# A change to a kernel

A Trainium2 kernel in Tile. Each change is traced through the code before it is run; then its result is given, and at the end why.

## The inputs

From the reference program:

~~~python
D_MODEL = 1024
BATCH = 1
SEQ = 512
DEPTH = 1
N_HEADS = 16
N_KV_HEADS = 2
GROUP = N_HEADS // N_KV_HEADS
HEAD_DIM = 64
WINDOW = 128
BLOCK = 128
ATTN_SCALE = 1.0 / math.sqrt(HEAD_DIM)
NEG_INF = -1e30
POOL_WINDOWS = (2, 4, 8, 16)
N_POOL_GROUPS = len(POOL_WINDOWS)
POOL_GROUP = 128
POOL_W = N_POOL_GROUPS * POOL_GROUP
Q_W = N_HEADS * HEAD_DIM
KV_W = N_KV_HEADS * HEAD_DIM
IN_W = Q_W + 2 * KV_W + POOL_W + 2 * D_MODEL
SPLITS = (Q_W, Q_W + KV_W, Q_W + 2 * KV_W, Q_W + 2 * KV_W + POOL_W, Q_W + 2 * KV_W + POOL_W + D_MODEL)
PEER_HEADS = 8
N_KEYS = 128
N_EXPERTS = N_KEYS * N_KEYS
D_KEY = 256
D_HALF = D_KEY // 2
PEER_TOPK = 16
PEER_CHUNK = 128
EPS = 1e-5
MIX_WIDTH = D_MODEL
ATTN_WIDTH = MIX_WIDTH // 2
ATTN_HEADS = ATTN_WIDTH // HEAD_DIM
SGU_WIDTH = MIX_WIDTH - ATTN_WIDTH
SGU_GROUP_DIM = 64
SGU_GROUPS = SGU_WIDTH // SGU_GROUP_DIM
SGU_CHUNK = 128
DILATED_PATTERNS = ((128, 1), (512, 4), (2048, 16))
BLOCK_Q = 128
ROPE_THETA = 500000.0
def setup_inputs(seed=0):
    out = dict(first_inputs(seed))
    for name, value in second_inputs(seed + 1).items():
        if name != "x":
            out[name + "_2"] = value
    return out
def setup_inputs(seed=0):
    import zlib
    import numpy as np
    out = dict(_drawn_inputs(seed))
    spreads = {}
    factors = {'attn_sinks': 5.386, 'sgu_ln_gain_2': 6.123, 'sgu_ln_bias_2': 33.727}
    for name, (base, spread) in spreads.items():
        noise = np.random.default_rng([zlib.crc32(name.encode()), seed]).standard_normal(out[name].shape)
        drawn = base * np.exp(spread * noise) if base else spread * noise
        out[name] = __import__('jax').numpy.asarray(drawn.astype(out[name].dtype))
    for name, factor in factors.items():
        out[name] = (out[name] * factor).astype(out[name].dtype)
    return out
~~~

## The kernel

This version passes the check below. Parts that the changes do not touch are left out, as marked.

~~~python
from contextlib import ExitStack
import numpy as np
import concourse.bass as bass
import concourse.tile as tile
from concourse import mybir
from concourse._compat import with_exitstack
F32 = mybir.dt.float32
F32R = mybir.dt.float32r
BF16 = mybir.dt.bfloat16
I32 = mybir.dt.int32
U32 = mybir.dt.uint32
AF = mybir.ActivationFunctionType
OP = mybir.AluOpType
AX = mybir.AxisListType
PSUM = bass.MemoryType.PSUM
S = 512
D = 1024
NT = S // 128
ND = D // 128
NEG = -1e30
NPARK = 68
NLEAD = 3
PARKED = [n for n in range(NLEAD, 128)
          if (n + 1 - NLEAD) * NPARK // (128 - NLEAD) > (n - NLEAD) * NPARK // (128 - NLEAD)]
PARKS = ((), (2, 1), (2, 2), (2, 1))
GATH = (0, 1, 3, 3)
RATE = (0.74, 2.6)
DECODE = {(1, 1): 0, (1, 4): 2, (2, 3): 3}
ON_DVE = ((), (0, 2), (0, 1, 2), (0, 1, 2))
INV_FREQ = [1.0, 0.1939227432012558, 0.03760603070259094, 0.007292664609849453,
            0.0014142135623842478, 0.00027424818836152554, 5.3182957344688475e-05, 1.0313385246263351e-05]
TWO_PI = [6.28125, 0.0019378662109375, -2.562999725341797e-06, 3.968374517882012e-09]
PI_LO = 3.1415925
def row_bcast(ap, n):
    return bass.AP(tensor=ap.tensor, offset=ap.offset, ap=[[0, 128], [1, n]])
@with_exitstack
def body(ctx: ExitStack, tc: tile.TileContext, A: dict, out: bass.AP):
    nc = tc.nc
    V, SC, PE, GP, SY = nc.vector, nc.scalar, nc.tensor, nc.gpsimd, nc.sync
    const = ctx.enter_context(tc.tile_pool(name="const", bufs=1, reuse_waits="tile"))
    sm = ctx.enter_context(tc.tile_pool(name="sm", bufs=8, reuse_waits="tile"))
    ident = const.tile([128, 128], F32, name="ident")
    b_in = const.tile([128, 30], F32, name="b_in")
    pool_scale = const.tile([128, 4], F32, name="pool_scale")
    eps = const.tile([128, 2], F32, name="eps")
    V.memset(eps[:, 0:1], 1e-5)
    V.memset(eps[:, 1:2], 1e-6)
    def sqrt_ahead(after):
        w = sm.tile([128, 1], F32, name="warm", bufs=1)
        SC.activation(w, after, AF.Square)
        SC.activation(w, w, AF.Sqrt)
    sqrt_ahead(eps[:, 0:1])
    gn = ctx.enter_context(tc.tile_pool(name="gn", bufs=2, reuse_waits="tile"))
    def gain(name):
        g = gn.tile([128, D], F32, name="gain", tag="gain")
        SY.dma_start(g, row_bcast(A[name], D))
        return g
    def f(ap):
        return ap.bitcast(F32)
    def rstd_newton(var, which):
        w = sm.tile([128, 4], F32, name="nw")
        x, y, a, r = [w[:, k:k + 1] for k in range(4)]
        V.tensor_scalar(x, var, (1e-5, 1e-6)[which], None, op0=OP.add)
        V.tensor_scalar(a.bitcast(U32), x.bitcast(U32), 1, None, op0=OP.logical_shift_right)
        V.tensor_scalar(y.bitcast(U32), a.bitcast(U32), -1.0, 1597463007.0, op0=OP.mult, op1=OP.add)
        for c in (-3.0, -12.0, -768.0):
            V.scalar_tensor_tensor(a, x, y, y, op0=OP.mult, op1=OP.mult)
            V.scalar_tensor_tensor(y, a, c, y, op0=OP.add, op1=OP.mult)
        V.tensor_scalar(r, y, -1.0 / 8192.0, None, op0=OP.mult)
        return r
    def rstd_of(ss, n, which):
        sd = sm.tile([128, 1], F32, name="sd")
        SC.activation(sd, ss, AF.Sqrt, bias=eps[:, which:which + 1], scale=1.0 / n)
        r = sm.tile([128, 1], F32, name="rs")
        V.reciprocal(r, sd)
        return r
    def sumsq(junk_pool, x, n, scale=1.0):
        junk = junk_pool.tile([128, n], BF16, name="junk", tag="junk", bufs=1)
        ss = sm.tile([128, 1], F32, name="ss")
        SC.activation(junk, x, AF.Square, scale=scale, accum_out=ss)
        return ss
    def first_half(junk_pool, y):
        ss = sumsq(junk_pool, y, 512)
        b = sm.tile([128, 1], F32, name="half")
        V.tensor_scalar(b, ss, 1.0 / D, 1e-6, op0=OP.mult, op1=OP.add)
        return b
    def rstd_halves(junk_pool, b, y):
        ss = sumsq(junk_pool, y, 512)
        sd = sm.tile([128, 1], F32, name="sd")
        SC.activation(sd, ss, AF.Sqrt, bias=b, scale=1.0 / D)
        r = sm.tile([128, 1], F32, name="rs")
        V.reciprocal(r, sd)
        return r
    def split_psum(ps, hi, lo, scale=None):
        if scale is None:
            SC.activation(hi, ps, AF.Copy)
            V.tensor_tensor(lo, ps, f(hi), op=OP.subtract)
        else:
            SC.activation(hi, ps, AF.Copy, scale=scale)
            V.scalar_tensor_tensor(lo, ps, scale, f(hi), op0=OP.mult, op1=OP.subtract)
    wps = []
    def wload(src, shape):
        pool = wps[-1]
        raw = pool.tile(shape, F32, name="wraw", tag="wraw", bufs=3)
        SY.dma_start(raw, src)
        hi = pool.tile(shape, F32R, name="whi", tag="whi")
        SC.activation(hi, raw, AF.Copy)
        lo = pool.tile(shape, F32R, name="wlo", tag="wlo")
        V.tensor_tensor(lo, raw, f(hi), op=OP.subtract)
        return hi, lo
    def mm3(ps, ah, al, bh, bl, start, stop):
        PE.matmul(ps, lhsT=ah, rhs=bh, start=start, stop=False)
        PE.matmul(ps, lhsT=ah, rhs=bl, start=False, stop=False)
        PE.matmul(ps, lhsT=al, rhs=bh, start=False, stop=stop)
    def to_feature(pst, xs_of, hi, lo, tiles=range(NT), nd=ND):
        for t in tiles:
            xs = xs_of(t)
            sl = slice(t * 128, (t + 1) * 128)
            for c in range(nd // 4):
                ps = pst.tile([128, 4, 128], F32, name="tr", tag="tr")
                for k in range(4):
                    d = 4 * c + k
                    PE.transpose(ps[:, k, :], xs[:, d * 128:(d + 1) * 128], ident)
                split_psum(ps, hi[:, 4 * c:4 * c + 4, sl], lo[:, 4 * c:4 * c + 4, sl])
    def fm_block(ps, wh, wl, xh, xl, nk):
        for k in range(nk):
            mm3(ps, wh[:, k, :], wl[:, k, :], xh[:, k, :], xl[:, k, :], k == 0, k == nk - 1)
    def halves(mm_pool, srcs, xh, xl, fill, parts=(0, 1)):
        ws = [wload(src, [128, ND, 128]) for src in srcs]
        pss = [mm_pool.tile([128, S], F32, name="mm", tag="mm") for _ in srcs]
        for part in parts:
            sl = slice(part * 256, part * 256 + 256)
            if part == parts[1]:
                fill()
            for (wh, wl), ps in zip(ws, pss):
                fm_block(ps[:, sl], wh, wl, xh[:, :, sl], xl[:, :, sl], ND)
        return pss
    def whole(x):
        return lambda k, sl: x[:, k, sl]
    def token_major(pools, wname, cols, nk, xh, xl, sink, lead=1, group=2, order=range(NT)):
        for n, c in enumerate(cols):
            pss = {t: p.tile([128, 512], F32, name="mm", tag="mm") for t, p in zip(order, pools)}
            kp0 = 0
            while kp0 < nk // 2:
                size = lead if n == 0 and kp0 == 0 else 1
                if kp0 + group >= nk // 2:
                    size = group
                kps = range(kp0, min(kp0 + size, nk // 2))
                ws = {kp: wload(A[wname][c, kp], [128, 2, 512]) for kp in kps}
                for t in order:
                    sl = slice(t * 128, (t + 1) * 128)
                    for kp in kps:
                        wh, wl = ws[kp]
                        for kk in range(2):
                            k = 2 * kp + kk
                            mm3(pss[t], xh(k, sl), xl(k, sl), wh[:, kk, :], wl[:, kk, :],
                                k == 0, k == nk - 1)
                    if kps[-1] == nk // 2 - 1:
                        sink(c, t, pss[t])
                kp0 = kps[-1] + 1
    with ExitStack() as st:
        wps.append(st.enter_context(tc.tile_pool(name="wpa", bufs=3, reuse_waits="tile")))
        ft = st.enter_context(tc.tile_pool(name="ft", bufs=1, reuse_waits="tile"))
        zq = st.enter_context(tc.tile_pool(name="zq", bufs=1, reuse_waits="tile"))
        sgp = st.enter_context(tc.tile_pool(name="sgp", bufs=1, reuse_waits="tile"))
        pmm = st.enter_context(tc.tile_pool(name="pmm", bufs=3, space=PSUM, reuse_waits="tile"))
        pst = st.enter_context(tc.tile_pool(name="pst", bufs=2, space=PSUM, reuse_waits="tile"))
        xh = ft.tile([128, ND, S], F32R, name="xh", tag="fh")
        xl = ft.tile([128, ND, S], F32R, name="xl", tag="fl")
        poh = zq.tile([128, 4, S], F32R, name="poh")
        pol = zq.tile([128, 4, S], F32R, name="pol")
        first = {}
        with ExitStack() as s1:
            wk = s1.enter_context(tc.tile_pool(name="wkn", bufs=2, reuse_waits="tile"))
            xts = []
            for t in range(NT):
                xt = wk.tile([128, D], F32, name="xt", bufs=4)
# ... lines 178 to 182 left out
            def xs_of(t):
                xt = xts[t]
                r = rstd_of(sumsq(wk, xt, D), D, 0)
                xs = wk.tile([128, D], F32, name="xs")
                V.scalar_tensor_tensor(xs, xt, r, g_mix, op0=OP.mult, op1=OP.mult)
                return xs
# ... lines 189 to 193 left out
        def zblock(blk):
            if blk in first:
                return first.pop(blk)
            wh, wl = wload(A["w_in"][blk], [128, ND, 128])
            ps = pmm.tile([128, S], F32, name="mm", tag="mm")
            fm_block(ps, wh, wl, xh, xl, ND)
            return ps
        with ExitStack() as s1:
            psc = s1.enter_context(tc.tile_pool(name="psc", bufs=1, space=PSUM, reuse_waits="tile"))
            zp = s1.enter_context(tc.tile_pool(name="zp", bufs=1, reuse_waits="tile"))
            mask = zp.tile([128, 256], F32, name="mask")
            SY.dma_start(mask, A["mask_swa"])
            sink = zp.tile([128, 16], F32, name="sink")
            SY.dma_start(sink, row_bcast(A["attn_sinks"], 16))
            recip = zp.tile([128, 4, 16], F32, name="recip")
            SY.dma_start(recip, A["pool_recip"])
            qs = [zp.tile([128, 8, S], F32R, name=f"qs{g}") for g in range(2)]
            kk = gn.tile([128, 2, S], F32R, name="kk", tag="gain")
            kl = gn.tile([128, 2, S], F32R, name="kl", tag="gain")
            own = (slice(0, 64), slice(64, 128))
            kT = zp.tile([128, S], F32, name="kT")
            vT = zp.tile([128, S], F32, name="vT")
            vtok = zp.tile([128, NT, 128], F32, name="vtok")
# ... lines 217 to 232 left out
            tps = pst.tile([128, 4, 128], F32, name="tr", tag="tr")
# ... lines 234 to 236 left out
            with ExitStack() as s2:
                wk = s2.enter_context(tc.tile_pool(name="wkp", bufs=2, reuse_waits="tile"))
                wgr = wk.tile([128, 4, 128], F32, name="wgr", bufs=1)
                SY.dma_start(wgr, A["w_pool_grp"])
                wgh = wk.tile([128, 4, 128], F32R, name="wgh", bufs=1)
                wgl = wk.tile([128, 4, 128], F32R, name="wgl", bufs=1)
                split_psum(wgr, wgh, wgl)
                for j in range(4):
                    ps = zblock(10 + j)
                    p = wk.tile([128, 16 + S], F32, name="pz")
# ... lines 247 to 249 left out
                    for lv in range(j + 1):
                        nx = wk.tile([128, 16 + S], F32, name="pw")
# ... lines 252 to 254 left out
                    ad = wk.tile([128, S], F32, name="pad", bufs=1)
# ... lines 256 to 258 left out
                    ah = wk.tile([128, S], F32R, name="pah", bufs=1)
                    al = wk.tile([128, S], F32R, name="pal", bufs=1)
                    split_psum(ad, ah, al)
                    ps = psc.tile([128, S], F32, name="sc", tag="sc", bufs=2)
                    mm3(ps, wgh[:, j, :], wgl[:, j, :], ah, al, True, True)
                    split_psum(ps, poh[:, j, :], pol[:, j, :], pool_scale[:, j:j + 1])
            att = s1.enter_context(tc.tile_pool(name="att", bufs=2, reuse_waits="tile"))
            oh = ft.tile([128, ND, S], F32R, name="oh")
            ol = ft.tile([128, ND, S], F32R, name="ol")
            for i in range(NT):
                nk = 1 if i == 0 else 2
                k0 = (i + 1 - nk) * 128
                o = att.tile([128, D], F32, name="otok", bufs=1)
                for g in range(2):
                    sl = slice(64 * g, 64 * g + 64)
                    mx = sm.tile([128, 8], F32, name="mx")
                    sb = att.tile([128, 8, 256], F32, name="sb")
                    for h in range(8):
                        if h % 2 == 0:
                            sp2 = psc.tile([128, 2, 256], F32, name="sc", tag="sc", bufs=2)
# ... lines 279 to 287 left out
                    m = sm.tile([128, 8], F32, name="m")
                    V.tensor_tensor(m, mx, sk, op=OP.max)
                    es = sm.tile([128, 8], F32, name="es")
                    V.tensor_tensor(es, sk, m, op=OP.subtract)
                    SC.activation(es, es, AF.Exp)
                    nm = sm.tile([128, 8], F32, name="nm")
                    V.tensor_scalar(nm, m, -1.0, None, op0=OP.mult)
                    sums = sm.tile([128, 8], F32, name="sums")
# ... lines 296 to 300 left out
                    po = psc.tile([128, 8, 64], F32, name="pv", tag="pv")
                    for hp in range(4):
                        tp = pst.tile([128, 4, 128], F32, name="tr", tag="tr")
                        pt = att.tile([128, 4, 128], F32, name="pt")
# ... lines 305 to 321 left out
                for c in range(2):
                    tp = pst.tile([128, 4, 128], F32, name="tr", tag="tr")
                    for k in range(4):
                        PE.transpose(tp[:, k, :], o[:, (4 * c + k) * 128:(4 * c + k + 1) * 128], ident)
                    split_psum(tp, oh[:, 4 * c:4 * c + 4, i * 128:(i + 1) * 128],
                               ol[:, 4 * c:4 * c + 4, i * 128:(i + 1) * 128])
            gates = []
            def gate(pool, c):
                for w in range(2):
                    blk = 14 + 8 * w + c
                    ps = zblock(blk)
                    s_ = pool.tile([128, S], F32, name=f"sg{w}{c}")
                    SC.activation(s_, ps, AF.Sigmoid, bias=b_in[:, blk:blk + 1])
                    gates.append(s_)
            for c in range(4):
                gate(sgp, c)
        resid = ctx.enter_context(tc.tile_pool(name="resid", bufs=1, side="right", reuse_waits="tile"))
        hres = resid.tile([128, NT, D], F32, name="hres")
        for t in range(NT):
            SY.dma_start(hres[:, t, :], A["x"][t * 128:(t + 1) * 128, :])
        with ExitStack() as s1:
            pmx = s1.enter_context(tc.tile_pool(name="pmx", bufs=2, space=PSUM, reuse_waits="tile"))
            sgq = s1.enter_context(tc.tile_pool(name="sgq", bufs=1, reuse_waits="tile"))
            for c in range(4, 8):
                gate(sgq, c)
            mh = ft.tile([128, ND, S], F32R, name="mh", tag="fh")
            ml = ft.tile([128, ND, S], F32R, name="ml", tag="fl")
            for c in range(8):
                sg = gates[2 * c:2 * c + 2]
                wh, wl = wload(A["w_attn_up"][c], [128, ND, 128])
                ps = pmm.tile([128, S], F32, name="mm", tag="mm")
# ... lines 353 to 355 left out
                ps = pmm.tile([128, S], F32, name="mm", tag="mm")
# ... lines 357 to 360 left out
            def to_h(c, t, ps):
                sl = slice(c * 512, (c + 1) * 512)
                V.tensor_tensor(hres[:, t, sl], hres[:, t, sl], ps, op=OP.add)
            sqrt_ahead(sg[0][:, 0:1])
            token_major([pmm] * 3 + [pmx], "w_o", range(2), ND, whole(mh), whole(ml), to_h)
    with ExitStack() as st:
        wp = st.enter_context(tc.tile_pool(name="wpb", bufs=4, reuse_waits="tile"))
        wps.append(wp)
        dram = st.enter_context(tc.tile_pool(name="dram", bufs=1, space=bass.MemoryType.DRAM))
        hp = st.enter_context(tc.tile_pool(name="hp", bufs=4, reuse_waits="tile"))
        gt = st.enter_context(tc.tile_pool(name="gt", bufs=4, reuse_waits="tile"))
        keep = st.enter_context(tc.tile_pool(name="keep", bufs=1, reuse_waits="tile"))
        psh = st.enter_context(tc.tile_pool(name="psh", bufs=2, space=PSUM, reuse_waits="tile"))
        TD = S - 128
        TG = 16
        NG = TD // TG
        wdr = dram.tile([NG, 128, 128, TG], F32, name="wdr")
        park = dram.tile([max(NPARK, 1), 128, TD], F32, name="park")
        gff = gain("g_ffn")
        io = keep.tile([128, 128], F32, name="io")
        SY.dma_start(io, row_bcast(A["iota"], 128))
        ix = keep.tile([128, 128], I32, name="ix")
        gw0 = keep.tile([128, 128], F32, name="gw0")
        ga = keep.tile([128, 128], F32, name="ga")
        xtok = keep.tile([128, D], F32, name="xtok")
        xh = keep.tile([128, ND, S], F32R, name="x2h")
        xl = keep.tile([128, ND, S], F32R, name="x2l")
        mix = ExitStack()
        pmm = mix.enter_context(tc.tile_pool(name="pmm2", bufs=2, space=PSUM, reuse_waits="tile"))
        with ExitStack() as s1:
            wk = s1.enter_context(tc.tile_pool(name="wk2", bufs=2, reuse_waits="tile"))
            pst = s1.enter_context(tc.tile_pool(name="pst2", bufs=2, space=PSUM, side="right", reuse_waits="tile"))
            def xs_of(t):
                xt = hres[:, t, :]
                r = rstd_of(sumsq(wk, xt, D), D, 0)
                xs = xtok if t == 0 else wk.tile([128, D], F32, name="xs")
                V.scalar_tensor_tensor(xs, xt, r, gff, op0=OP.mult, op1=OP.mult)
                return xs
            with tc.high_priority():
                to_feature(pst, xs_of, xh, xl, (0, 1))
            def rest():
                with tc.high_priority():
                    to_feature(pst, xs_of, xh, xl, (2, 3))
            first = halves(pmm, [A["w_query"][0], A["w_query"][1]], xh, xl, rest)
        def h_block(n):
            uh, ul = wload(A["u_cols"][n], [128, ND, 128])
            ps = psh.tile([128, TD], F32, name="hps", tag="hps")
            fm_block(ps, uh, ul, xh[:, :, 128:], xl[:, :, 128:], ND)
            hg = hp.tile([128, TD], F32, name="hg", tag="hg")
            SC.activation(hg, ps, AF.Gelu)
            return hg
        def park_blocks():
            for k, n in enumerate(PARKED):
                SY.dma_start(park[k], h_block(n))
                yield
        def gather_steps():
            a = ga
            for h in range(8):
                hs = slice(16 * h, 16 * h + 16)
                for s_ in range(16 * h, 16 * h + 16):
                    u = gt.tile([128, D], F32, name="gu", tag="gu")
# ... lines 422 to 425 left out
                    yield
                SC.activation(a[:, hs], a[:, hs], AF.Gelu)
                V.tensor_tensor(a[:, hs], a[:, hs], gw0[:, hs], op=OP.mult)
                for s_ in range(16 * h, 16 * h + 16):
                    v = gt.tile([128, D], F32, name="gv", tag="gu")
# ... lines 431 to 437 left out
        def spread(gen, n):
            for _ in range(n):
                next(gen, None)
        with mix as s1:
            rt = s1.enter_context(tc.tile_pool(name="rt", bufs=1, reuse_waits="tile"))
            psc = s1.enter_context(tc.tile_pool(name="psc2", bufs=2, space=PSUM, reuse_waits="tile"))
            psw = s1.enter_context(tc.tile_pool(name="psw", bufs=2, space=PSUM, reuse_waits="tile"))
            si = rt.tile([128, NT, 16, 16], U32, name="si")
            fv = rt.tile([128, NT, 8, 16], F32, name="fv")
            fi = rt.tile([128, NT, 8, 16], U32, name="fi")
            quick = ExitStack()
            rq = quick.enter_context(tc.tile_pool(name="rq", bufs=1, reuse_waits="tile"))
            sv = rq.tile([128, NT, 16, 16], F32, name="sv")
            def top16(vals, idx, src, work):
                V.max(vals[:, 0:8], src)
                V.max_index(idx[:, 0:8], vals[:, 0:8], src)
                V.match_replace(work, vals[:, 0:8], src, -3.0e38)
                V.max(vals[:, 8:16], work)
                V.max_index(idx[:, 8:16], vals[:, 8:16], work)
            for hp_ in range(16):
                if hp_ < len(first):
                    ps = first[hp_]
                else:
                    wh, wl = wload(A["w_query"][hp_], [128, ND, 128])
                    ps = pmm.tile([128, S], F32, name="mm", tag="mm")
                    fm_block(ps, wh, wl, xh, xl, ND)
                q2 = rq.tile([128, S], F32, name="q2", bufs=2)
                SC.activation(q2, ps, AF.Copy)
                sk = rq.tile([128, 128], F32, name="sk", bufs=2)
                SY.dma_start(sk, A["sub_keys"][hp_])
                ps = psc.tile([128, NT, 128], F32, name="sc", tag="sc")
                for t in range(NT):
                    PE.matmul(ps[:, t, :], lhsT=q2[:, t * 128:(t + 1) * 128], rhs=sk)
                sc = rq.tile([128, NT, 128], F32, name="rsc", bufs=3)
                SC.activation(sc, ps, AF.Copy)
                spread(parks, 1)
                for t in range(NT):
                    tmp = rq.tile([128, 128], F32, name="rtmp", bufs=2)
# ... lines 476 to 479 left out
                cand = rq.tile([128, NT, 112], F32, name="cand", bufs=2)
# ... lines 481 to 486 left out
                for t in range(NT):
                    ctmp = rq.tile([128, 112], F32, name="ctmp", bufs=2)
                    top16(fv[:, t, h, :], fi[:, t, h, :], cand[:, t, :], ctmp)
            def decode(t):
                sif = rt.tile([128, 16, 16], BF16, name="sif", bufs=2)
                V.tensor_copy(sif, si[:, t])
                fif = fi[:, t].rearrange("p h s -> p (h s)")
                over = rt.tile([128, 128], U32, name="over")
# ... lines 495 to 498 left out
                for w in range(2):
                    spread(parks, 1)
                    ab = rt.tile([128, 128], U32, name=f"ab{w}")
                    if w == 0:
                        V.tensor_scalar(ab, fif, 4, None, op0=OP.logical_shift_right)
                    else:
                        V.tensor_scalar(ab, fif, 15, None, op0=OP.bitwise_and)
                    abf = rt.tile([128, 128], F32, name=f"abf{w}")
                    V.tensor_copy(abf, ab)
                    eq = rt.tile([128, 8, 16, 16], BF16, name="eq", bufs=2)
# ... lines 509 to 515 left out
                    sl_ = rt.tile([128, 128], F32, name=f"sel{w}")
                    V.tensor_tensor(sl_, eqf[:, :, 0], eqf[:, :, 1], op=OP.add)
                    sel.append(sl_)
                gw = gw0 if t == 0 else rt.tile([128, 128], F32, name="gw")
                g3 = gw.rearrange("p (h s) -> p h s", h=8)
                V.tensor_tensor(g3, fv[:, t], fv[:, t, :, 0:1].to_broadcast([128, 8, 16]), op=OP.subtract)
                SC.activation(gw, gw, AF.Exp)
                gs = sm.tile([128, 8], F32, name="gs")
# ... lines 524 to 526 left out
                if t == 0:
                    ixf = rt.tile([128, 128], F32, name="ixf")
# ... lines 529 to 531 left out
                tp = psw.tile([128, 4, 128], F32, name="wps", tag="wps")
                for k, y in enumerate((sel[0], sel[1], gw)):
                    PE.transpose(tp[:, k, :], y, ident)
                sT = rt.tile([128, 3, 128], F32, name="sT", bufs=2)
                SC.activation(sT, tp[:, 0:3, :], AF.Copy)
                nT = rt.tile([128, 3, 128], F32, name="nT", bufs=2)
                SC.activation(nT, tp[:, 0:3, :], AF.Copy, scale=-1.0)
                return sT, nT
            def gate_matrix(t, q, sT, nT):
                stg = rw.tile([128, 128, TG], F32, name="stg", bufs=2)
                for c in range(TG // 8):
                    t8 = q * TG + 8 * c
                    oj = rw.tile([128, 8, 128], F32, name="oj", bufs=2)
                    V.tensor_tensor(oj, io[:, None, :].to_broadcast([128, 8, 128]),
                                    sT[:, 1, t8:t8 + 8, None].to_broadcast([128, 8, 128]), op=OP.is_equal)
                    for e in range(2):
                        pool, tag = ((psw, "wps"), (pmm, "mm"))[e]
                        ps = pool.tile([128, 4, 128], F32, name="wps", tag=tag)
                        for k in range(4):
                            tok = t8 + 4 * e + k
                            dve = k in ON_DVE[t]
                            og = rw.tile([128, 128], F32, name="og", tag="ogv" if dve else "oga", bufs=6)
                            if dve:
                                V.tensor_scalar(og, io, sT[:, 0, tok:tok + 1], sT[:, 2, tok:tok + 1],
                                                op0=OP.is_equal, op1=OP.mult)
                            else:
                                SC.activation(og, io, AF.Abs, bias=nT[:, 0, tok:tok + 1])
                                SC.activation(og, og, AF.Relu, scale=nT[:, 2, tok:tok + 1],
                                              bias=sT[:, 2, tok:tok + 1])
                            PE.matmul(ps[:, k, :], lhsT=oj[:, 4 * e + k, :], rhs=og)
                        o = 8 * c + 4 * e
                        SC.activation(stg[:, :, o:o + 4].rearrange("p i t -> p t i"), ps, AF.Copy)
                SY.dma_start(wdr[(t - 1) * (128 // TG) + q], stg)
                spread(parks, PARKS[t][q % 2])
# ... lines 566 to 568 left out
            rw = s1.enter_context(tc.tile_pool(name="rw", bufs=2, reuse_waits="tile"))
# ... lines 570 to 577 left out
        dn = st.enter_context(tc.tile_pool(name="dn", bufs=2, reuse_waits="tile"))
        wd = st.enter_context(tc.tile_pool(name="wd", bufs=3, reuse_waits="tile"))
        psa = st.enter_context(tc.tile_pool(name="psa", bufs=1, space=PSUM, reuse_waits="tile"))
        acc = [[psa.tile([128, 512], F32, name=f"acc{t}{c}") for c in range(2)] for t in range(3)]
        def parked(n):
            return n in PARKED
        raws, spl, hgs, hws, wts = {}, {}, {}, {}, {}
        def dload(kind, n):
            if n >= 128:
                return
            if kind == "u":
                if parked(n):
                    hg = hp.tile([128, TD], F32, name="hg", tag="hg")
# ... lines 591 to 593 left out
                pool, src = wp, A["u_cols"][n].rearrange("p k j -> p (k j)")
            else:
                pool, src = wd, A["v_experts"][n * 128:(n + 1) * 128, :]
            raw = pool.tile([128, D], F32, name="wraw", tag="wraw", bufs=3)
            SY.dma_start(raw, src)
            raws[kind, n] = raw
        def dsplit(kind, n):
            if n >= 128 or (kind == "u" and parked(n)):
                return
            pool = wp if kind == "u" else wd
            raw = raws.pop((kind, n))
            hi = pool.tile([128, D], F32R, name="whi", tag="whi")
            SC.activation(hi, raw, AF.Copy)
            lo = pool.tile([128, D], F32R, name="wlo", tag="wlo")
            V.tensor_tensor(lo, raw, f(hi), op=OP.subtract)
            spl[kind, n] = hi, lo
        def wtile(g):
            if g < 16:
                wt = dn.tile([128, NG, 8, TG], F32, name="wt")
                SY.dma_start(wt, wdr[:, :, 8 * g:8 * g + 8, :].rearrange("g j i t -> j g i t"))
                wts[g] = wt
        def h_stage(n):
            if n >= 128:
                return
            if not parked(n):
                uh, ul = [y.rearrange("p (k j) -> p k j", k=ND) for y in spl.pop(("u", n))]
                ps = psh.tile([128, TD], F32, name="hps", tag="hps")
                fm_block(ps, uh, ul, xh[:, :, 128:], xl[:, :, 128:], ND)
                hg = hp.tile([128, TD], F32, name="hg", tag="hg")
                SC.activation(hg, ps, AF.Gelu)
            else:
                hg = hgs.pop(n)
            hw = dn.tile([128, TD], F32, name="hw")
            V.tensor_tensor(hw.rearrange("p (g t) -> p g t", g=NG), hg.rearrange("p (g t) -> p g t", g=NG),
                            wts[n // 8][:, :, n % 8, :], op=OP.mult)
            hh = dn.tile([128, TD], F32R, name="hh", bufs=4)
            hl = dn.tile([128, TD], F32R, name="hl", bufs=4)
# ... lines 631 to 633 left out
        def v_stage(n):
            hh, hl = hws.pop(n)
            vh, vl = spl.pop(("v", n))
            if n >= 125:
                tail[n] = hh, hl, vh, vl
            for t in range(3 if n < 125 else 0):
                sl = slice(t * 128, (t + 1) * 128)
                for c in range(2):
                    cs = slice(c * 512, (c + 1) * 512)
                    mm3(acc[t][c], hh[:, sl], hl[:, sl], vh[:, cs], vl[:, cs], n == 0, n == 127)
        with tc.manual_schedule():
            for m in range(NLEAD):
# ... lines 646 to 657 left out
            for n in range(128):
# ... lines 659 to 665 left out
                dsplit("v", n + 2)
                want += RATE[0 if parked(n) else 1]
                due = int(want) - done
                done += due
# ... lines 670 to 674 left out
            for t in range(3):
                sl = slice(t * 128, (t + 1) * 128)
                for n in range(125, 128):
                    hh, hl, vh, vl = tail[n]
                    for c in range(2):
                        cs = slice(c * 512, (c + 1) * 512)
                        mm3(acc[t][c], hh[:, sl], hl[:, sl], vh[:, cs], vl[:, cs], False, n == 127)
            spread(gathers, 256)
        for t in range(3):
            for c in range(2):
                cs = slice(c * 512, (c + 1) * 512)
                V.tensor_tensor(hres[:, t + 1, cs], hres[:, t + 1, cs], acc[t][c], op=OP.add)
    with ExitStack() as st:
        wps.append(st.enter_context(tc.tile_pool(name="wpc", bufs=4, reuse_waits="tile")))
        def xs_norm(wk, t, g):
            xt = hres[:, t, :]
            r = rstd_of(sumsq(wk, xt, D), D, 1)
            xs = wk.tile([128, D], F32, name="xs")
            V.scalar_tensor_tensor(xs, xt, r, g, op0=OP.mult, op1=OP.mult)
            return xs
        with ExitStack() as s2:
            ft = s2.enter_context(tc.tile_pool(name="ft3", bufs=1, side="right", reuse_waits="tile"))
            tk = s2.enter_context(tc.tile_pool(name="tk3", bufs=1, side="right", reuse_waits="tile"))
            wk = s2.enter_context(tc.tile_pool(name="wk3", bufs=2, side="right", reuse_waits="tile"))
            pmm = s2.enter_context(tc.tile_pool(name="pmm3", bufs=4, space=PSUM, reuse_waits="tile"))
            pst = s2.enter_context(tc.tile_pool(name="pst3", bufs=2, space=PSUM, reuse_waits="tile"))
            psc = s2.enter_context(tc.tile_pool(name="psc3", bufs=1, space=PSUM, reuse_waits="tile"))
            mask = tk.tile([128, 512], F32, name="mask_d")
            SY.dma_start(mask, A["mask_dil"])
            wsT = tk.tile([128, 8, 128], F32, name="wsT")
# ... lines 705 to 707 left out
            bsp = tk.tile([128, 8], F32, name="bsp")
            SY.dma_start(bsp, A["b_sp"])
            pos_i = tk.tile([128, NT], I32, name="pos_i")
            SY.dma_start(pos_i, A["positions"])
            pos = tk.tile([128, NT], F32, name="pos")
            V.tensor_copy(pos, pos_i)
            ang = tk.tile([128, NT, 8], F32, name="ang")
            for j in range(8):
                V.tensor_scalar(ang[:, :, j], pos, INV_FREQ[j], None, op0=OP.mult)
            kk = tk.tile([128, NT, 8], F32, name="kk")
# ... lines 718 to 723 left out
            sin = tk.tile([128, NT, 1, 8], F32, name="sin")
            cos = tk.tile([128, NT, 1, 8], F32, name="cos")
            SC.activation(sin[:, :, 0, :], ang, AF.Sin)
            an = tk.tile([128, NT, 8], F32, name="an")
# ... lines 728 to 731 left out
            xh = ft.tile([128, ND, S], F32R, name="x3h", tag="xh")
            xl = ft.tile([128, ND, S], F32R, name="x3l", tag="xl")
            with tc.tile_pool(name="wkx", bufs=2, reuse_waits="tile") as wkx:
                gfin = gain("ln_final_g")
                gpre = gain("g_pre2")
                def xs_final(t):
                    xt = hres[:, t, :]
                    r = rstd_of(sumsq(wkx, xt, D), D, 0)
                    V.scalar_tensor_tensor(xt, xt, r, gfin, op0=OP.mult, op1=OP.mult)
                    return xs_norm(wkx, t, gpre)
                to_feature(pst, xs_final, xh, xl)
            gln = gain("g_ln2")
            qk_T = [tk.tile([128, 4, S], F32, name=f"qkT{w}", tag=f"qkT{w}") for w in range(2)]
            va = tk.tile([128, NT, 512], F32, name="va")
            gu = tk.tile([128, NT, 512], F32, name="gu")
            gv = tk.tile([128, NT, 512], F32, name="gv")
            s3 = s2.enter_context(ExitStack())
            att = s3.enter_context(tc.tile_pool(name="att3", bufs=2, reuse_waits="tile"))
            def proj(c, t, ps):
                if c < 2:
                    q = wk.tile([128, 8, 64], F32, name="qtok", tag="qtok")
                    SC.activation(q, ps.rearrange("p (h d) -> p h d", h=8), AF.Copy,
                                  scale=0.125 if c == 0 else 1.0)
                    x1, x2 = q[:, :, 0:8], q[:, :, 8:16]
                    cb = cos[:, t].to_broadcast([128, 8, 8])
                    sb_ = sin[:, t].to_broadcast([128, 8, 8])
                    r1 = wk.tile([128, 8, 8], F32, name="r1", bufs=1)
                    r2 = wk.tile([128, 8, 8], F32, name="r2", bufs=1)
                    r3 = wk.tile([128, 8, 8], F32, name="r3", bufs=1)
                    r4 = wk.tile([128, 8, 8], F32, name="r4", bufs=1)
                    V.tensor_tensor(r1, x1, cb, op=OP.mult)
                    V.tensor_tensor(r2, x2, sb_, op=OP.mult)
                    V.tensor_tensor(r3, x2, cb, op=OP.mult)
                    V.tensor_tensor(r4, x1, sb_, op=OP.mult)
                    V.tensor_tensor(x1, r1, r2, op=OP.subtract)
                    V.tensor_tensor(x2, r3, r4, op=OP.add)
                    tp = pst.tile([128, 4, 128], F32, name="tr", tag="tr")
                    qf = q.rearrange("p h d -> p (h d)")
                    for k in range(4):
                        PE.transpose(tp[:, k, :], qf[:, k * 128:(k + 1) * 128], ident)
                    V.tensor_copy(qk_T[c][:, :, t * 128:(t + 1) * 128], tp)
                elif c == 2:
                    SC.activation(va[:, t, :], ps, AF.Copy)
                elif c == 3:
                    SC.activation(gu[:, t, :], ps, AF.Gelu)
                    V.tensor_tensor(gu[:, t, :], gu[:, t, :], gv[:, t, :], op=OP.mult)
                    half_feature(gu[:, t, :], t, 4)
                else:
                    y = gv[:, t, :]
                    SC.activation(y, ps, AF.Gelu)
                    st_ = sm.tile([128, 6], F32, name="bst")
                    V.bn_stats(st_, y)
                    ag = sm.tile([128, 2], F32, name="bag")
                    V.bn_aggr(ag, st_)
                    r = rstd_newton(ag[:, 1:2], 0)
                    V.tensor_scalar(y, y, ag[:, 0:1], r, op0=OP.subtract, op1=OP.mult)
                    V.tensor_tensor(y, y, gln[:, :512], op=OP.mult)
                    V.tensor_tensor(y, y, gln[:, 512:], op=OP.add)
            token_major([pmm] * 4, "w_in_2", (0, 1), ND, whole(xh), whole(xl), proj, lead=2)
            ch = [ft.tile([128, 4, S], F32R, name="ca")]
            cl = [ft.tile([128, 4, S], F32R, name="cb")]
            gcat = gain("g_cat2")
            def half_feature(y, t, k0):
                xs = wk.tile([128, 512], F32, name="xs2", tag="qtok")
                if k0 == 0:
                    r = rstd_newton(sumsq(wk, y, 512, 512 ** -0.5), 1)
                else:
                    r = rstd_of(sumsq(wk, y, 512), 512, 1)
                V.scalar_tensor_tensor(xs, y, r, gcat[:, k0 * 128:k0 * 128 + 512], op0=OP.mult, op1=OP.mult)
                ps = pst.tile([128, 4, 128], F32, name="tr", tag="tr")
                for k in range(4):
                    PE.transpose(ps[:, k, :], xs[:, k * 128:(k + 1) * 128], ident)
                sl = slice(t * 128, (t + 1) * 128)
                split_psum(ps, ch[k0 // 4][:, :, sl], cl[k0 // 4][:, :, sl])
            def scores(t):
                N = (t + 1) * 128
                sb = att.tile([128, 8, 512 if t % 2 else 384], F32, name="sb", tag=f"sb{t % 2}", bufs=1)
                mx = sm.tile([128, 8], F32, name="mx")
                for h in range(8):
                    sl = slice(64 * (h % 2), 64 * (h % 2) + 64)
                    sp = psc.tile([128, 512], F32, name="sc", tag="sc")
                    PE.matmul(sp[:, :N], lhsT=qk_T[0][sl, h // 2, t * 128:(t + 1) * 128], rhs=qk_T[1][sl, h // 2, :N])
                    V.tensor_tensor_reduce(out=sb[:, h, :N], in0=sp[:, :N], in1=mask[:, 512 - N:], scale=1.0,
                                           scalar=-3.0e38, op0=OP.add, op1=OP.max, accum_out=mx[:, h:h + 1])
                nm = sm.tile([128, 8], F32, name="nm")
                V.tensor_scalar(nm, mx, -1.0, None, op0=OP.mult)
                sums = sm.tile([128, 8], F32, name="sums")
                for h in range(8):
                    SC.activation(sb[:, h, :N], sb[:, h, :N], AF.Exp, bias=nm[:, h:h + 1],
                                  accum_out=sums[:, h:h + 1])
                V.reciprocal(sums, sums)
                return sb, sums
            def values(t, sb, sums):
                nk = t + 1
                o = att.tile([128, 512], F32, name="otok", bufs=1)
                po = psc.tile([128, 8, 64], F32, name="pv", tag="pv")
                for h in range(8):
                    tp = pst.tile([128, 4, 128], F32, name="tr", tag="tr")
                    for k in range(nk):
                        PE.transpose(tp[:, k, :], sb[:, h, k * 128:(k + 1) * 128], ident)
                    pt = att.tile([128, 4, 128], F32, name="pt")
                    if h % 2:
                        SC.activation(pt[:, :nk, :], tp[:, :nk, :], AF.Copy)
                    else:
                        V.tensor_copy(pt[:, :nk, :], tp[:, :nk, :])
                    for k in range(nk):
                        PE.matmul(po[:, h, :], lhsT=pt[:, k, :], rhs=va[:, k, h * 64:(h + 1) * 64],
                                  start=(k == 0), stop=(k == nk - 1))
                V.tensor_tensor(o.rearrange("p (h d) -> p h d", h=8), po,
                                sums[:, :, None].to_broadcast([128, 8, 64]), op=OP.mult)
                half_feature(o, t, 0)
            def spatial():
                for g in range(8):
                    ps = psc.tile([128, NT, 64], F32, name="sc", tag="sc")
                    sl = slice(64 * g, 64 * g + 64)
                    PE.matmul(ps, lhsT=wsT[:, g, :], rhs=gv[:, :, sl])
                    SC.activation(gv[:, :, sl], ps, AF.Identity, bias=bsp[:, g:g + 1])
            got = {3: scores(3)}
            token_major([pmm] * 4, "w_in_2", (2,), ND, whole(xh), whole(xl), proj)
            got[2] = scores(2)
            values(3, *got[3])
            token_major([pmm] * 4, "w_in_2", (4,), ND, whole(xh), whole(xl), proj)
# ... lines 854 to 856 left out
            values(1, *got[1])
            values(0, *got[0])
            spatial()
            ch.append(tk.tile([128, 4, S], F32R, name="cc", tag="qkT0"))
            cl.append(tk.tile([128, 4, S], F32R, name="cd", tag="qkT1"))
            token_major([pmm] * 4, "w_in_2", (3,), ND, whole(xh), whole(xl), proj)
            s3.close()
            gpm = gain("post_mix")
            gpf = gain("g_pf2")
            yt = ft.tile([128, NT, D], F32, name="yt", tag="xh")
            x4 = st.enter_context(tc.tile_pool(name="x4", bufs=1, reuse_waits="tile"))
            x4h = x4.tile([128, ND, S], F32R, name="x4h", tag="x4h")
            x4l = x4.tile([128, ND, S], F32R, name="x4l")
            part = {}
            def to_y(c, t, ps):
                if c == 0:
                    SC.activation(yt[:, t, 0:512], ps, AF.Copy)
                    part[t] = first_half(wk, yt[:, t, 0:512])
                else:
                    r = rstd_halves(wk, part[t], ps)
                    for h, y in ((1, ps), (0, yt[:, t, 0:512])):
                        hs = slice(h * 512, h * 512 + 512)
                        V.scalar_tensor_tensor(yt[:, t, hs], y, r, gpm[:, hs], op0=OP.mult, op1=OP.mult)
                    V.tensor_tensor(hres[:, t, :], hres[:, t, :], yt[:, t, :], op=OP.add)
                    r = rstd_of(sumsq(wk, hres[:, t, :], D), D, 1)
                    V.scalar_tensor_tensor(yt[:, t, :], hres[:, t, :], r, gpf, op0=OP.mult, op1=OP.mult)
                    if t > 1:
                        to_feature(pst, lambda t: yt[:, t, :], x4h, x4l, (t,))
            token_major([pmm] * 4, "w_out_2", range(2), ND, lambda k, sl: ch[k // 4][:, k % 4, sl], lambda k, sl: cl[k // 4][:, k % 4, sl], to_y, group=3, order=(3, 2, 1, 0))
            pss = halves(pmm, [A[w][c] for c in range(2) for w in ("w_gate", "w_up")], x4h, x4l,
                         lambda: to_feature(pst, lambda t: yt[:, t, :], x4h, x4l, (1, 0)), (1, 0))
            sg01 = gn.tile([128, 2, S], F32, name="sg01", tag="gain")
            for c in range(2):
                SC.activation(sg01[:, c, :], pss[2 * c], AF.Silu)
                V.tensor_tensor(sg01[:, c, :], sg01[:, c, :], pss[2 * c + 1], op=OP.mult)
        with ExitStack() as s2:
            wk = s2.enter_context(tc.tile_pool(name="wk4", bufs=2, reuse_waits="tile"))
            ft = s2.enter_context(tc.tile_pool(name="ft4", bufs=1, reuse_waits="tile"))
            pmm = s2.enter_context(tc.tile_pool(name="pmm4", bufs=8, space=PSUM, reuse_waits="tile"))
            def fblock(w, c):
                wh, wl = wload(A[w][c], [128, ND, 128])
                ps = pmm.tile([128, S], F32, name="mm", tag="mm")
                fm_block(ps, wh, wl, x4h, x4l, ND)
                return ps
            gpf = gain("post_ffn")
            fh = ft.tile([128, 22, S], F32R, name="fh")
            fl = ft.tile([128, 22, S], F32R, name="fl")
            for c in range(22):
                if c < 2:
                    sg = sg01[:, c, :]
                else:
                    ps = fblock("w_gate", c)
                    sg = wk.tile([128, S], F32, name="sg")
# ... lines 910 to 913 left out
            yf = x4.tile([128, NT, D], F32, name="yf", tag="x4h")
            part = {}
            def to_f(c, t, ps):
                if c == 0:
                    SC.activation(yf[:, t, 0:512], ps, AF.Copy)
                    part[t] = first_half(wk, yf[:, t, 0:512])
                if c == 1:
                    r = rstd_halves(wk, part[t], ps)
                    for h, y in ((1, ps), (0, yf[:, t, 0:512])):
                        hs = slice(h * 512, h * 512 + 512)
                        V.scalar_tensor_tensor(yf[:, t, hs], y, r, gpf[:, hs], op0=OP.mult, op1=OP.mult)
                        V.tensor_tensor(yf[:, t, hs], yf[:, t, hs], hres[:, t, hs], op=OP.add)
                        SY.dma_start(out[t * 128:(t + 1) * 128, hs], yf[:, t, hs])
            token_major([pmm] * 4, "w_down", range(2), 22, whole(fh), whole(fl), to_f)
def _cols(w):
    k, n = w.shape
    return np.ascontiguousarray(w.reshape(k // 128, 128, n // 128, 128).transpose(2, 1, 0, 3))
def _rows(w):
    k, n = w.shape
    return np.ascontiguousarray(w.reshape(k // 256, 2, 128, n // 512, 512).transpose(3, 0, 2, 1, 4))
def _part(v):
    return np.ascontiguousarray(v.reshape(-1, 128).T)
def prepare(I):
    I = {k: np.asarray(v) for k, v in I.items()}
    A = {}
# ... lines 939 to 960 left out
    A["positions"] = _part(I["positions_2"][0])
    A["w_in_2"] = _rows(I["w_in_2"][0])
    A["g_ln2"] = np.concatenate([I["sgu_ln_gain_2"][0], I["sgu_ln_bias_2"][0]])
    A["w_sp"] = np.ascontiguousarray(I["sgu_w_spatial_2"][0].transpose(2, 0, 1))
# ... lines 965 to 970 left out
    A["post_ffn"] = I["post_ffn_norm_2"][0]
    A["ident"] = np.eye(128, dtype=np.float32)
    rel = np.arange(128)[:, None] - (np.arange(256)[None, :] - 128)
    A["mask_swa"] = np.where((rel >= 0) & (rel < 128), 0.0, NEG).astype(np.float32)
    dist = np.arange(128)[:, None] + 384 - np.arange(512)[None, :]
    mult = (((dist >= 0) & (dist <= 128)).astype(int) + ((dist >= 0) & (dist % 4 == 0))
            + ((dist >= 0) & (dist % 16 == 0)))
# ... lines 978 to 983 left out
def kernel(**inputs):
    import concourse.bacc as _bacc
    from concourse.bass_utils import run_bass_kernel_spmd as _run
    nc = _bacc.Bacc("TRN2", target_bir_lowering=False, num_devices=1)
    arrays, aps = {}, {}
    for name, a in prepare(inputs).items():
        arrays[f"in_{name}_dram"] = a
        aps[name] = nc.dram_tensor(f"in_{name}_dram", a.shape, mybir.dt.from_np(a.dtype), kind="ExternalInput").ap()
    out = nc.dram_tensor("out_0_dram", (S, D), F32, kind="ExternalOutput").ap()
# ... lines 993 to 997 left out
~~~

## The check

Each version is built for the chip and then run in the instruction-level simulator with its race detector on. The run must end, and the outputs must be finite and agree with the reference within bounds. A version can fail by a data race, a semaphore race, a deadlock, NaN or inf, wrong values, a read of memory that it has not written, or a refusal by the build. The simulator fills memory that was never written with NaN and refuses most reads of bytes that still belong to an earlier tile. Tile gives a tile its slot at its first write; tiles of one tag take their slots in the order in which the code first writes them, while other ready work may be reordered; a deadlock over slots is found when the kernel is built. The race detector takes semaphore waits and drains, with what follows from them, as order. Queue order serves between TensorE's matmuls and transposes, except in the row-tile case below; on another engine it does not order a compute instruction's write after an earlier compute instruction's read, whatever the distance. It also counts as data races, when nothing orders them, two engines on one PSUM bank and 32-partition quadrant, reads included; two matmuls from different row tiles of one tiling mode into one bank and quadrant; and two Pool instructions in which different Q7 cores both read or both write the same 16 partitions, the cores being counted from each operand's start partition. A wait on an engine's compute instruction covers its earlier compute instructions. Most reads of SBUF or PSUM bytes last written under another tensor's name are refused, padding included.

## Change 1, to the kernel above

~~~diff
--- before.py
+++ after.py
@@ -741,15 +741,16 @@
                     return xs_norm(wkx, t, gpre)
                 to_feature(pst, xs_final, xh, xl)
             gln = gain("g_ln2")
-            qk_T = [tk.tile([128, 4, S], F32, name=f"qkT{w}", tag=f"qkT{w}") for w in range(2)]
+            qt = tk.tile([128, NT, 512], F32, name="qt", tag="qkT0")
+            ks = tk.tile([128, 8, S], F32R, name="ks", tag="qkT1")
+            own = (slice(0, 64), slice(64, 128))
             va = tk.tile([128, NT, 512], F32, name="va")
-            gu = tk.tile([128, NT, 512], F32, name="gu")
-            gv = tk.tile([128, NT, 512], F32, name="gv")
             s3 = s2.enter_context(ExitStack())
             att = s3.enter_context(tc.tile_pool(name="att3", bufs=2, reuse_waits="tile"))
             def proj(c, t, ps):
                 if c < 2:
-                    q = wk.tile([128, 8, 64], F32, name="qtok", tag="qtok")
+                    q = qt[:, t, :] if c == 0 else wk.tile([128, 512], F32, name="qtok", tag="qtok")
+                    q = q.rearrange("p (h d) -> p h d", h=8)
                     SC.activation(q, ps.rearrange("p (h d) -> p h d", h=8), AF.Copy,
                                   scale=0.125 if c == 0 else 1.0)
                     x1, x2 = q[:, :, 0:8], q[:, :, 8:16]
@@ -765,17 +766,23 @@
                     V.tensor_tensor(r4, x1, sb_, op=OP.mult)
                     V.tensor_tensor(x1, r1, r2, op=OP.subtract)
                     V.tensor_tensor(x2, r3, r4, op=OP.add)
-                    tp = pst.tile([128, 4, 128], F32, name="tr", tag="tr")
-                    qf = q.rearrange("p h d -> p (h d)")
-                    for k in range(4):
-                        PE.transpose(tp[:, k, :], qf[:, k * 128:(k + 1) * 128], ident)
-                    V.tensor_copy(qk_T[c][:, :, t * 128:(t + 1) * 128], tp)
+                    if c == 1:
+                        tp = pst.tile([128, 4, 128], F32, name="tr", tag="tr")
+                        qf = q.rearrange("p h d -> p (h d)")
+                        for k in range(4):
+                            PE.transpose(tp[:, k, :], qf[:, k * 128:(k + 1) * 128], ident)
+                        cols = slice(t * 128, (t + 1) * 128)
+                        for g in range(2):
+                            hi = ks[own[g], g::2, cols]
+                            SC.activation(hi, tp[own[g]], AF.Copy)
+                            V.tensor_tensor(ks[own[1 - g], g::2, cols], tp[own[g]], f(hi), op=OP.subtract)
                 elif c == 2:
                     SC.activation(va[:, t, :], ps, AF.Copy)
                 elif c == 3:
-                    SC.activation(gu[:, t, :], ps, AF.Gelu)
-                    V.tensor_tensor(gu[:, t, :], gu[:, t, :], gv[:, t, :], op=OP.mult)
-                    half_feature(gu[:, t, :], t, 4)
+                    gu = wk.tile([128, 512], F32, name="gu2", tag="qtok")
+                    SC.activation(gu, ps, AF.Gelu)
+                    V.tensor_tensor(gu, gu, gv[:, t, :], op=OP.mult)
+                    half_feature(gu, t, 4)
                 else:
                     y = gv[:, t, :]
                     SC.activation(y, ps, AF.Gelu)
@@ -807,10 +814,19 @@
                 N = (t + 1) * 128
                 sb = att.tile([128, 8, 512 if t % 2 else 384], F32, name="sb", tag=f"sb{t % 2}", bufs=1)
                 mx = sm.tile([128, 8], F32, name="mx")
+                tp = pst.tile([128, 4, 128], F32, name="tr", tag="tr")
+                for k in range(4):
+                    PE.transpose(tp[:, k, :], qt[:, t, k * 128:(k + 1) * 128], ident)
+                qh = wk.tile([128, 8, 128], F32R, name="qh", bufs=1)
+                ql = wk.tile([128, 8, 128], F32R, name="ql", bufs=1)
+                for g in range(2):
+                    for rows in own:
+                        SC.activation(qh[rows, g::2, :], tp[own[g]], AF.Copy)
+                        V.tensor_tensor(ql[rows, g::2, :], tp[own[g]], f(qh[own[g], g::2, :]), op=OP.subtract)
                 for h in range(8):
-                    sl = slice(64 * (h % 2), 64 * (h % 2) + 64)
                     sp = psc.tile([128, 512], F32, name="sc", tag="sc")
-                    PE.matmul(sp[:, :N], lhsT=qk_T[0][sl, h // 2, t * 128:(t + 1) * 128], rhs=qk_T[1][sl, h // 2, :N])
+                    PE.matmul(sp[:, :N], lhsT=qh[:, h, :], rhs=ks[:, h, :N], start=True, stop=False)
+                    PE.matmul(sp[:, :N], lhsT=ql[:, h, :], rhs=ks[:, h, :N], start=False, stop=True)
                     V.tensor_tensor_reduce(out=sb[:, h, :N], in0=sp[:, :N], in1=mask[:, 512 - N:], scale=1.0,
                                            scalar=-3.0e38, op0=OP.add, op1=OP.max, accum_out=mx[:, h:h + 1])
                 nm = sm.tile([128, 8], F32, name="nm")
@@ -850,15 +866,17 @@
             token_major([pmm] * 4, "w_in_2", (2,), ND, whole(xh), whole(xl), proj)
             got[2] = scores(2)
             values(3, *got[3])
-            token_major([pmm] * 4, "w_in_2", (4,), ND, whole(xh), whole(xl), proj)
             got[1] = scores(1)
             values(2, *got[2])
             got[0] = scores(0)
+            gv = tk.tile([128, NT, 512], F32, name="gv", tag="qkT0")
+            token_major([pmm] * 4, "w_in_2", (4,), ND, whole(xh), whole(xl), proj)
             values(1, *got[1])
             values(0, *got[0])
             spatial()
-            ch.append(tk.tile([128, 4, S], F32R, name="cc", tag="qkT0"))
-            cl.append(tk.tile([128, 4, S], F32R, name="cd", tag="qkT1"))
+            cc = tk.tile([128, 2, 4, S], F32R, name="cc", tag="qkT1")
+            ch.append(cc[:, 0])
+            cl.append(cc[:, 1])
             token_major([pmm] * 4, "w_in_2", (3,), ND, whole(xh), whole(xl), proj)
             s3.close()
             gpm = gain("post_mix")
~~~

### Trace

1. The diff, hunk by hunk.
- Hunk 1: `qk_T` is replaced by `qt` [128,4,512] F32 (tag `qkT0`) and `ks` [128,8,512] F32R (tag `qkT1`). `gu` and `gv` lose their own tiles in `tk`. For `c == 0`, `proj` writes q into `qt[:, t, :]`.
- Hunk 2: only `c == 1` transposes. K goes into `ks` as hi on `own[g]` and lo on `own[1 - g]`. `gu` becomes a `wk` tile under tag `qtok`.
- Hunk 3: `scores` transposes `qt` into a `tr` tile of `pst`, builds `qh` and `ql` [128,8,128] F32R (`bufs=1`), and issues two matmuls per head into `sp`.
- Hunk 4: the column-4 projection moves after `scores(0)`. `gv` takes tag `qkT0`; `cc` [128,2,4,512] F32R takes tag `qkT1` and is split into `ch[1]`, `cl[1]`.

2. Layout and values of `ks`. Transpose k of `qf[:, k*128:(k+1)*128]` puts head 2k on partitions 0-63 and head 2k+1 on 64-127. `g::2` selects heads g, g+2, g+4, g+6, so slice k is head 2k+g, matching `tp[own[g]]`, shape [64,4,128]. For g=0, hi lands on 0-63 and lo on 64-127; for g=1 the reverse. Both inputs of the subtract start on `own[g]`, one in PSUM and one in SBUF. The output starts on the other half, at partition 0 or 64; the Trainium skill's VectorE page treats an output's start quadrant as separate from the inputs' and names a refusal only for SBUF inputs that differ. With t = 0..3 all 512 columns are written before `scores(3)` reads `:512`.

3. `qh` and `ql`, run by hand.
- g=0, rows=0-63: `qh[0:64]` is written, then read as `f(qh[own[0], 0::2, :])`.
- g=0, rows=64-127: the copy writes the other half; the subtract reads 0-63, written one trip earlier.
- g=1, rows=0-63: the copy writes `qh[0:64, 1::2]`, but the subtract reads `qh[own[1], 1::2, :]`, partitions 64-127 of the odd heads.
- g=1, rows=64-127: only here does `SC.activation(qh[rows, g::2, :], tp[own[g]], AF.Copy)` write those bytes.

Is the third trip's read covered by an earlier write? `own = (slice(0, 64), slice(64, 128))` fixes the order, low half first for both g. The second trip wrote partitions 64-127 only for `0::2`, the even heads. So `qh[64:128, 1::2, :]` is read one trip before its first write. Tile traces this as a read followed by a write, so the write is ordered after the read on every schedule. In `scores(3)`, the first call, the bytes were never written under `qh`: they are unwritten or belong to an earlier tensor of a closed pool. In later calls the `bufs=1` slot holds the previous `qh` tile's bytes. This is a read of memory the tile has not written.

4. The products. With `qh` duplicated on both halves, `qh[:, h].T @ ks[:, h]` contracts 128 partitions and gives qh·khi + qh·klo; the `ql` matmul adds ql·khi + ql·klo. `start=True` then `start=False` in one bank is a proper group, and both use the full row tile. The arithmetic is right for even heads. For odd heads `ql[0:64]` carries the result of the read in step 3.

5. PSUM. `tp` shares tag `tr` with 2 slots of one bank each (4×128×4 = 2048 bytes), so the bank count stays 4+2+2 = 8. ScalarE and VectorE both read `tp`; on the second trip the copy reads `tp[own[0]]` while the first subtract reads the same quadrants. Tile's bank tracker serialises two engines on one bank within a tensor, which closes this.

6. Slots of `qkT0` and `qkT1`, one each. `gv` is first written in the column-4 projection, traced after `scores(0)`, whose transposes are the last readers of `qt`. Those depend on nothing from `gv`. `cc` is first written in `half_feature(gu, t, 4)`, after the last score matmul. Sizes agree: `qt` and `gv` 8 KiB, `ks` and `cc` 16 KiB. The closure `proj` finds `gv` bound before `c == 4` runs.

7. Tag `qtok`, 2 slots. In `c == 3`, `gu` holds one slot and `xs` takes the other, with `V.scalar_tensor_tensor(xs, y, r, ...)` reading the first. For t=0 these are slots A and B. The `gu` of t=1 needs A, released after that instruction; the `xs` of t=1 needs B, released after four transposes. First writes follow code order, so no cycle forms. The order `scores(1)`, `values(2)`, `scores(0)` is kept, so `sb1` and `sb0` are freed by `values(3)` and `values(2)` as needed. `sums` from `sm` has 8 slots for 4 tiles.

8. Space. Before, `tk` held qkT0 8, qkT1 8, `va` 8, `gu` 8, `gv` 8 = 40 KiB. After, it holds qkT0 8, qkT1 16, `va` 8 = 32 KiB. `wk` gains `qh` 4 and `ql` 4 KiB. The net change is 0, with `wk` at most 8 KiB larger during the `wkx` phase while `tk` is 8 KiB smaller.

9. Operands. F32R outputs from ScalarE and VectorE into SBUF, read back through `f()`, are the form of `split_psum`. Matmul operands are both F32R, K=128, M=128, N = 512, 384, 256, 128, within one bank. Each subtract takes one PSUM input, which the Trainium skill's PSUM page allows. The copies move data from partitions 0-63 to 64-127 through dim 0 of each operand; the Trainium skill does not say that such a shift is refused.

10. Weighing. Slots, banks and space close in steps 5 to 8. A refusal of the partition-shifted F32R writes is possible but has no printed line behind it. The read in step 3 is certain on every schedule and is met in `scores(3)`, at g=1 with rows 0-63, before any value made from it reaches a matmul. The region was most likely used by earlier pools, and the read should be refused outright. The forecast is a failure by a read of `qh[64:128, 1::2, :]` before it is written.

Verdict before the run: it reads memory that it has not written, or goes out of bounds (chance of passing: 3 in 100).

### Result

The version read memory that it had not written, or went out of bounds.

~~~text
RuntimeError: Attempt to read data for sbuf tensor qh_16372 (id: 2827) accessed memory that's potentially conflicting with
  - x2h_2917 (line 386, id: 353)
~~~

## Trying a fix

Step 3 found this fault: the refused read of qh_16372 (id 2827) is its third-trip read, on bytes still held by x2h_2917 (line 386, id 353). The repair must put both half copies of each g before its subtracts.

~~~diff
--- before.py
+++ after.py
@@ -823,4 +823,5 @@
                     for rows in own:
                         SC.activation(qh[rows, g::2, :], tp[own[g]], AF.Copy)
+                    for rows in own:
                         V.tensor_tensor(ql[rows, g::2, :], tp[own[g]], f(qh[own[g], g::2, :]), op=OP.subtract)
                 for h in range(8):
~~~

For g=1 both copies now come first, so `qh[64:128, 1::2, :]` is written before either subtract reads it, and Tile orders the reads after it. Tiles, slots, banks and space stay as they were. What remains is what the first refusal hid: the half-shifted writes, the reuse of `qkT0` and `qkT1`, and values at the bounds. Steps 5 to 8 cover the slots and the products are complete, so a pass is likely. Chance of passing: 90 in 100.

The patched version passed the check.

The run confirms that the read of `qh` before its write is gone and that nothing it hid fails; the patched version was not run on a chip. The patch cures the fault. It gives up starting the first subtract before the second copy. "must put both half copies" is too strong: only `qh[own[g], g::2, :]` has to come first. `x2h` is not "still held": its pool `keep` is closed. Reading `f(qh[rows, g::2, :])` is another place to mend, untried.

## Why change 1 failed

The deciding rule is the check's: most reads of SBUF or PSUM bytes last written under another tensor's name are refused, and this subtract's read is one of them. The order that breaks it comes from the code. Before the change, one `V.tensor_copy` over all partitions filled each block of `qk_T`, so both halves were written before the score matmuls read one half per head through `sl`.

By the code, a chip would be harmed too (not run): `lhsT=ql[:, h, :]` carries the stale bytes into the scores of heads 1, 3, 5 and 7.

The trace in hindsight. Step 3 decided it. Step 10's guess of a refusal is settled by the message, which names the earlier owner.

The sizes recount: 8+8+8+8+8 = 40 KiB before, 8+16+8 = 32 KiB after, plus 4+4 KiB in `wk`. Step 8 gives these sums as all that `tk` holds, which is too little: `mask_d`, `wsT` and smaller tiles are also in `tk`, unchanged on both sides, so the difference stands.

The patched version keeps the partition-shifted F32R writes doubted in steps 9 and 10, and the slot, bank and space arrangements of steps 5 to 8, so build and simulator accept them; on a chip they are not run. Step 7's order of `scores(1)`, `values(2)`, `scores(0)` comes from the diff's context lines.

To carry over. When a loop fills a tile half by half and each trip reads back one fixed half, run every combination of the outer and inner index and confirm that the half being read was written first in each one.
